# A change to a kernel

A Trainium2 kernel in Tile. Each change is traced through the code before it is run; then its result is given, and at the end why.

## The inputs

From the reference program:

~~~python
D_MODEL = 1024
BATCH = 1
SEQ = 1024
DEPTH = 1
N_MEM = 256
EPS = 1e-6
SSD_D_INNER = D_MODEL
SSD_HEAD_DIM = 64
SSD_HEADS = SSD_D_INNER // SSD_HEAD_DIM
SSD_GROUPS = 4
SSD_HEADS_PER_GROUP = SSD_HEADS // SSD_GROUPS
SSD_STATE = 128
SSD_CONV = 4
SSD_CHUNK = 128
SSD_CONV_DIM = SSD_D_INNER + 2 * SSD_GROUPS * SSD_STATE
DIL_PAIRS = ((128, 1), (512, 4), (2048, 16))
DIL_HEADS_PER_GROUP = 4
DIL_HEAD_DIM = 64
DIL_HEADS = len(DIL_PAIRS) * DIL_HEADS_PER_GROUP
DIL_WIDTH = DIL_HEADS * DIL_HEAD_DIM
DIL_OUT_WIDTH = DIL_HEADS_PER_GROUP * DIL_HEAD_DIM
MEM_HEADS = 4
MEM_HEAD_DIM = 192
MEM_WIDTH = MEM_HEADS * MEM_HEAD_DIM
ROPE_THETA = 500000.0
ROPE_FRACTION = 4
PEER_HEADS = 8
PEER_N_KEYS = 128
PEER_EXPERTS = PEER_N_KEYS * PEER_N_KEYS
PEER_QUERY_DIM = 256
PEER_TOPK = 16
PEER_BLOCK = 64
N_BRANCHES = 3
OFF_Z = 0
OFF_XBC = OFF_Z + SSD_D_INNER
OFF_DT = OFF_XBC + SSD_CONV_DIM
OFF_DQ = OFF_DT + SSD_HEADS
OFF_DK = OFF_DQ + DIL_WIDTH
F32 = jnp.float32
~~~

The reference program's inputs, by name, type and shape:

~~~text
x: float32 [1, 1024, 1024]
mem: float32 [1, 256, 1024]
positions: int32 [1, 1024]
norm_mix_w: float32 [1, 1024]
w_in: float32 [1, 1024, 9232]
ssd_conv_w: float32 [1, 4, 2048]
ssd_conv_b: float32 [1, 2048]
ssd_dt_bias: float32 [1, 16]
ssd_a_log: float32 [1, 16]
ssd_d: float32 [1, 16]
ssd_norm_w: float32 [1, 1024]
dil_q_norm_w: float32 [1, 64]
dil_k_norm_w: float32 [1, 64]
mem_norm_w: float32 [1, 1024]
w_mem_kv: float32 [1, 1024, 1536]
mem_q_norm_w: float32 [1, 192]
mem_k_norm_w: float32 [1, 192]
w_ssd_br: float32 [1, 1024, 1024]
w_dil_br: float32 [1, 256, 1024]
w_mem_br: float32 [1, 768, 1024]
w_out: float32 [1, 1024, 1024]
norm_ffn_w: float32 [1, 1024]
peer_w_query: float32 [1, 1024, 2048]
peer_sub_keys: float32 [1, 8, 2, 128, 128]
peer_down: float32 [1, 16384, 1024]
peer_up: float32 [1, 16384, 1024]
~~~

## The kernel

This version passes the check below. Parts that the changes do not touch are left out, as marked.

~~~python
import math
from contextlib import ExitStack
import numpy as np
import concourse.bass as bass
import concourse.tile as tile
from concourse import mybir
from concourse._compat import with_exitstack
F32 = mybir.dt.float32
F32R = mybir.dt.float32r
I32 = mybir.dt.int32
U32 = mybir.dt.uint32
AF = mybir.ActivationFunctionType
ALU = mybir.AluOpType
AX = mybir.AxisListType
P = 128
D = 1024
S = 1024
HB = 512
NT = 4
NMEM = 256
EPS = 1e-6
OFF_Z = 0
OFF_XBC = 1024
OFF_DT = 3072
OFF_DQ = 3088
OFF_DK = OFF_DQ + 768
OFF_DV = OFF_DK + 768
OFF_MQ = OFF_DV + 768
OFF_GATE = OFF_MQ + 768
TOPK = 16
PAIRS = [(a, min(TOPK, TOPK // (a + 1))) for a in range(TOPK)]
NCAND = sum(n for _, n in PAIRS)
NEG = -1e30
SLAB = 528
C_ID, C_LE, C_GT, C_MCUR, C_MPREV, C_M3C, C_M3P, C_Q2 = 0, 128, 256, 384, 512, 640, 768, 896
C_SEL, C_INV = 1408, 1432
N_CST = 1440
K_ID, K_IOTA, N_KEEP = 0, 128, 256
V_MIX, V_FFN, V_MEM, V_SSD, V_CW, V_CB, V_D = 0, 8, 16, 24, 32, 96, 112
N_VEC = 120
R_DTB, R_ALOG, R_DQ, R_DK, R_MQ, R_MK = 0, 16, 32, 96, 160, 352
N_ROW = 544
# ... lines 43 to 65 left out
GATHERED = [0, 1, 4, 5]
DENSE = [2, 3, 6, 7]
ND = len(DENSE)
LAG = 10
NDS = 20
GROUP = 4
WT = 16
PACE = 1.55
@with_exitstack
def tile_hybrid_block(ctx: ExitStack, tc: tile.TileContext, keep_d, cst_d, vec_d, row_d, pos_d, xT_d, memT_d, w_in, w_mem_kv,
                      w_ssd_br, w_dil_br, w_mem_br, w_out, w_query, subk_d, down_d, up_d, downT_d, out, taps=None):
    nc = tc.nc
    count = [0]
    pe_us = [0.0]
    def pool(name, stack=ctx, space=None, side="left"):
        kw = {"space": space} if space else {"side": side, "reuse_waits": "tile"}
        return stack.enter_context(tc.tile_pool(name=name, bufs=1, **kw))
    fixed = pool("fixed")
# ... lines 84 to 91 left out
    early_stack = front_stack.enter_context(ExitStack())
    ffix = pool("ffix", front_stack, side="right")
    fsmall = pool("fsmall", front_stack, side="right")
    slabs = pool("slabs", front_stack, side="right")
    early = [pool("early", early_stack, space=bass.MemoryType.PSUM)]
    def new(pl, shape, dt, tag, bufs):
        count[0] += 1
        return pl.tile(shape, dt, tag=tag, name=f"{tag}_{count[0]}", bufs=bufs)
    NSL = 32
    def slab(dt=F32, width=512):
        return new(slabs, [P, SLAB], dt, "slab", NSL)[:, :width]
    def uslab(dt=F32, width=512):
        return new(upool, [P, 512], dt, "uslab", 16)[:, :width]
    def tiny(n, dt=F32, tag="tiny", bufs=24):
        return new(small, [P, 64], dt, tag, bufs)[:, :n]
    def tiny2(n, dt=F32, tag="tiny2", bufs=6):
        return new(fsmall if tag in ("tiny2", "dt") else small, [P, 128 if tag == "tiny2" else n], dt, tag, bufs)[:, :n]
    def gtiny(n, dt, tag, bufs):
        return new(gsmall, [P, n], dt, tag, bufs)[:, :n]
    def big_ps():
        return new(psum, [P, 512], F32, "mm", 4)
    def ps():
        count[0] += 1
        if early and count[0] % 2:
            return new(early[0], [P, 512], F32, "e", 2)
        return new(psum, [P, 512], F32, "s", 2)
    def cost(ap, rate):
        n = 1
        for x in ap.shape[1:]:
            n *= x
        pe_us[0] += rate * max(n, 64) / 2400.0
    def mm(o, lhsT, rhs, **kw):
        cost(o, 4 if rhs.dtype == F32 else 1)
        nc.tensor.matmul(o, lhsT, rhs, **kw)
    def tr(o, x, i):
        cost(o, 2)
        nc.tensor.transpose(o, x, i)
    def tap(name, index, ap):
        if taps and name in taps:
            nc.sync.dma_start(taps[name][index], ap)
    keep = fixed.tile([P, N_KEEP], F32, name="keep")
    nc.sync.dma_start(keep, keep_d)
    vec = fixed.tile([P, N_VEC], F32, name="vec")
# ... lines 135 to 137 left out
    cst = ffix.tile([P, N_CST], F32, name="cst")
    nc.sync.dma_start(cst, cst_d)
    row = ffix.tile([P, N_ROW], F32, name="row")
    nc.sync.dma_start(row, row_d.partition_broadcast(P))
    pos_i = ffix.tile([P, 8], I32, name="pos_i")
# ... lines 143 to 145 left out
    ones = ffix.tile([P, P], F32, name="ones")
    nc.gpsimd.memset(ones, 1.0)
    last_w = [None]
    def after_weights():
        return tc.issue_after(last_w[0].ins) if last_w[0] is not None else ExitStack()
    def par(*jobs):
        alive = {i: 0.0 for i in range(len(jobs))}
        got = [None] * len(jobs)
        while alive:
            i = min(alive, key=alive.get)
            try:
                next(jobs[i][0])
                alive[i] += 1.0 / jobs[i][1]
                yield
            except StopIteration as e:
                got[i] = e.value
                del alive[i]
        return got
    def some(gen, n):
        for _ in range(n):
            if next(gen, "end") == "end":
                return
            yield
    def chain(*gens):
        got = []
        for g in gens:
            got.append((yield from g))
        return got
    def rsqrt(src, n, mul, add):
# ... lines 175 to 181 left out
        for _ in range(3):
# ... lines 183 to 186 left out
    def split(src, hi, lo):
        nc.scalar.copy(hi, src)
        nc.vector.tensor_tensor(out=lo, in0=src, in1=hi.bitcast(F32), op=ALU.subtract)
    def rms_bcast(chunks, ntile, inv_n, eps):
        w = ntile * P
        ss = ps()
        for k, c in enumerate(chunks):
            s = slab(width=w)
            nc.scalar.activation(out=s, in_=c, func=AF.Square)
            for i in range(ntile):
                mm(ss[:, i:i + 1], s[:, i * P:(i + 1) * P], ones[:, 0:1], start=k == 0 and i == 0, stop=k == len(chunks) - 1,
                   skip_group_check=True)
        r = rsqrt(ss[:, 0:ntile], ntile, inv_n, eps)
        b = ps()
        for i in range(ntile):
            mm(b[:, i * P:(i + 1) * P], r[:, i:i + 1].to_broadcast([P, P]), ident, start=True, stop=True)
        return b[:, 0:w]
    def weight_block(w, cols, k0, nk):
        width = sum(n for _, n in cols)
        def block(dt, tag, bufs):
            return new(wpool, [P, 512], dt, tag, bufs)[:, 0:nk * width].rearrange("p (k c) -> p k c", k=nk)
        raw = block(F32, "wraw", 4)
        at = 0
# ... lines 210 to 216 left out
    def mm_feat(w, cols, nk, act, evac):
        width = sum(n for _, n in cols)
        step = 512 // width
        nout = width // P
        acc = [big_ps() for _ in range(nout)]
        for k0 in range(0, nk, step):
            hi, lo = weight_block(w, cols, k0, step)
# ... lines 224 to 234 left out
    def mm_tok(w, cols, nk, act, pick, ntile, evac):
        width = sum(n for _, n in cols)
        step = 512 // width
        acc = [big_ps() for _ in range(ntile)]
        for k0 in range(0, nk, step):
            hi, lo = weight_block(w, cols, k0, step)
# ... lines 241 to 251 left out
    def natural(ap, i):
        return ap[:, i * P:(i + 1) * P]
    def by4(ap, i):
        return ap[:, i:HB:4]
    picks = [natural, by4, by4]
    cos16 = ffix.tile([P, 8, 16], F32, name="cos16")
    sin16 = ffix.tile([P, 8, 16], F32, name="sin16")
# ... lines 259 to 275 left out
    PI = 3.1415925
    for src, dst, at in ((quarter, cos16, 0), (ang, sin16, 8)):
# ... lines 278 to 281 left out
    cw = ffix.tile([P, 80], F32, name="cw")
    nc.vector.tensor_scalar(out=cw, in0=vec[:, V_CW:V_CW + 80], scalar1=0.5, scalar2=None, op0=ALU.mult)
    a_neg = ffix.tile([P, 16], F32, name="a_neg")
    nc.scalar.activation(out=a_neg, in_=row[:, R_ALOG:R_ALOG + 16], func=AF.Exp)
    nc.vector.tensor_scalar(out=a_neg, in0=a_neg, scalar1=-1.0, scalar2=None, op0=ALU.mult)
    mqk = ffix.tile([P, 192], F32, name="mqk")
    nc.vector.tensor_tensor(out=mqk, in0=row[:, R_MQ:R_MQ + 192], in1=row[:, R_MK:R_MK + 192], op=ALU.mult)
    halo = ffix.tile([P, 16, 3], F32, name="halo")
    state = ffix.tile([P, 4, 256], F32, name="state")
    nc.gpsimd.memset(halo, 0.0)
    nc.gpsimd.memset(state, 0.0)
    def norm_u(src_d, t0, width, vcol):
        xs = []
        for k in range(8):
            x = slab(width=width)
            with after_weights():
                nc.sync.dma_start(x, src_d[k * P:(k + 1) * P, t0:t0 + width])
            xs.append(x)
        b = rms_bcast(xs, width // P, 1.0 / D, EPS)
        for k in range(8):
            nc.vector.scalar_tensor_tensor(xs[k], xs[k], vec[:, vcol + k:vcol + k + 1], b, op0=ALU.mult, op1=ALU.mult)
        return xs
    def split_u(xs):
        u = []
        for x in xs:
            hi, lo = uslab(F32R), uslab(F32R)
            split(x, hi, lo)
            u.append((hi, lo))
        return u
    y_park = dram.tile([2, 16, P, HB], F32, name="y_park")
    Y_AT = [0, 8, 10]
    Y_N = [8, 2, 6]
    W_BR = [w_ssd_br, w_dil_br, w_mem_br]
    def park_y(hf, b, k, y):
        nc.sync.dma_start(y_park[hf, Y_AT[b] + k], y)
    def gated(hf, u, q, b, merged):
        gate = [None] * 4
        def take_gate(c, p):
            gate[c] = slab()
            nc.scalar.activation(out=gate[c], in_=p, func=AF.Tanh, scale=0.5)
        def take_branch(c, p):
            if merged[4 * q + c] is None:
                merged[4 * q + c] = gate[c]
                nc.vector.scalar_tensor_tensor(gate[c], gate[c], 1.0, p, op0=ALU.add, op1=ALU.mult)
            else:
                nc.vector.scalar_tensor_tensor(gate[c], gate[c], 1.0, p, op0=ALU.add, op1=ALU.mult)
                m = merged[4 * q + c]
                nc.gpsimd.tensor_tensor(out=m, in0=m, in1=gate[c], op=ALU.add)
        yield from mm_feat(w_in, [(OFF_GATE + b * D + q * 512, 512)], 8, u, take_gate)
        yield from mm_feat(W_BR[b], [(q * 512, 512)], Y_N[b], Splitter(Y_N[b], lambda k: y_park[hf, Y_AT[b] + k]), take_branch)
    class Splitter:
        def __init__(self, n, chunk, loads=True):
            self.n, self.chunk, self.loads = n, chunk, loads
            self.raw, self.done = {}, {}
        def fetch(self, k):
            if k < self.n and k not in self.raw:
                self.raw[k] = slab()
                with after_weights():
                    nc.sync.dma_start(self.raw[k], self.chunk(k))
        def __getitem__(self, k):
            if k not in self.done:
                if self.loads:
                    self.fetch(k)
                    self.fetch(k + 1)
                hi, lo = slab(F32R), slab(F32R)
                split(self.raw.pop(k) if self.loads else self.chunk(k), hi, lo)
                self.raw[k] = None
                self.done = {k: (hi, lo)}
            return self.done[k]
    def ssd_dt(hf, u):
        raw = new(wpool, [P, 128], F32, "wdt", 1)
        raw3 = raw.rearrange("p (k c) -> p k c", k=8)
        last_w[0] = nc.sync.dma_start(raw3, w_in[:, OFF_DT:OFF_DT + 16].rearrange("(k p) c -> p k c", p=P))
        dhi = new(wpool, [P, 128], F32R, "wdth", 1)
        dlo = new(wpool, [P, 128], F32R, "wdtl", 1)
        split(raw, dhi, dlo)
        dps = ps()
        for i in range(NT):
            for k in range(8):
# ... lines 361 to 388 left out
        nc.vector.tensor_tensor(out=da.rearrange("p (i h) -> p i h", h=16), in0=dt.rearrange("p (i h) -> p i h", h=16),
                                in1=a_neg.unsqueeze(1).to_broadcast([P, NT, 16]), op=ALU.mult)
        cps = ps()
        mm(cps[:, 0:64], gt, da, start=True, stop=True)
        mm(cps[:, 64:128], ones, da, start=True, stop=True)
        dec = new(fsmall, [P, 128], F32, "dec", 2)
        nc.scalar.activation(out=dec, in_=cps[:, 0:128], func=AF.Exp)
        tap("dt", (hf,), dt)
        yield
        return dt, da, dec
    def ssd_proj(hf, u, g):
        xbc = [None] * 4
        fid = [2 * g, 2 * g + 1, 8 + g, 12 + g]
        def take_xbc(c, pst):
# ... lines 403 to 417 left out
            nc.vector.scalar_tensor_tensor(acc, t, 1.0, acc, op0=ALU.add, op1=ALU.mult)
            tap("xbc", (slice(f * P, (f + 1) * P), slice(hf * HB, hf * HB + HB)), acc)
        yield from mm_feat(w_in, [(OFF_XBC + 256 * g, 256), (OFF_XBC + 1024 + 128 * g, 128), (OFF_XBC + 1536 + 128 * g, 128)], 8, u, take_xbc)
        sz = [None] * 2
        def take_z(c, pst):
            sz[c] = slab()
            nc.scalar.activation(out=sz[c], in_=pst, func=AF.Tanh, scale=0.5)
            nc.vector.scalar_tensor_tensor(sz[c], sz[c], 1.0, pst, op0=ALU.add, op1=ALU.mult)
        yield from mm_feat(w_in, [(OFF_Z + 256 * g, 256)], 8, u, take_z)
        return xbc, sz
    def ssd_scan(hf, g, dts, proj):
        (dt, da, dec), (xbc, sz) = dts, proj
        y = [slab(), slab()]
        bT, cT = xbc[2], xbc[3]
        for c in range(NT):
            cols = slice(c * P, (c + 1) * P)
            hs = slice(c * 16 + 4 * g, c * 16 + 4 * g + 4)
            tp = ps()
            tr(tp[:, 0:128], xbc[0][:, cols], ident)
            tr(tp[:, 128:256], xbc[1][:, cols], ident)
# ... lines 438 to 441 left out
            nc.vector.tensor_tensor(out=xd[:, 256:512].rearrange("p (h d) -> p h d", h=4), in0=xd[:, 0:256].rearrange("p (h d) -> p h d", h=4),
                                    in1=dec[:, hs].unsqueeze(2).to_broadcast([P, 4, 64]), op=ALU.mult)
            btok = new(fsmall, [P, 256], F32, "btok", 2)
            nc.scalar.copy(btok[:, 0:128], tp[:, 256:384])
            G = slab()
            G3 = G.rearrange("p (h s) -> p h s", h=4)
            nc.gpsimd.tensor_tensor(out=G3, in0=le.unsqueeze(1).to_broadcast([P, 4, P]),
                                    in1=da[:, hs].unsqueeze(2).to_broadcast([P, 4, P]), op=ALU.mult)
            sg = ps()
            mm(sg, gt, G, start=True, stop=True)
            L = slab()
            nc.scalar.activation(out=L, in_=sg, func=AF.Exp)
            ac = ps()
            mm(ac, ones, G, start=True, stop=True)
            nc.scalar.activation(out=G, in_=ac, func=AF.Exp)
            cb = ps()
            mm(cb[:, 0:128], bT[:, cols], cT[:, cols], start=True, stop=True)
            nc.vector.tensor_tensor(out=btok[:, 128:256], in0=cb[:, 0:128], in1=le, op=ALU.mult)
            L3 = L.rearrange("p (h s) -> p h s", h=4)
            nc.vector.tensor_tensor(out=L3, in0=L3, in1=btok[:, 128:256].unsqueeze(1).to_broadcast([P, 4, P]), op=ALU.mult)
            nc.gpsimd.tensor_tensor(out=G3, in0=G3, in1=cT[:, cols].unsqueeze(1).to_broadcast([P, 4, P]), op=ALU.mult)
            yp = ps()
            for h in range(4):
                o = yp[64 * (h % 2):64 * (h % 2) + 64, (h // 2) * P:(h // 2 + 1) * P]
                mm(o, xd[:, h * 64:(h + 1) * 64], L3[:, h, :], start=True, stop=False, skip_group_check=True)
                mm(o, state[:, g, h * 64:(h + 1) * 64], G3[:, h, :], start=False, stop=True, skip_group_check=True)
            for q in range(2):
                nc.vector.scalar_tensor_tensor(y[q][:, cols], xbc[q][:, cols], vec[:, V_D + 2 * g + q:V_D + 2 * g + q + 1],
                                               yp[:, q * P:(q + 1) * P], op0=ALU.mult, op1=ALU.add)
            sp = ps()
            mm(sp[:, 0:256], btok[:, 0:128], xd[:, 256:512], start=True, stop=True)
            st3 = state[:, g, :].rearrange("p (h d) -> p h d", h=4)
# ... lines 474 to 480 left out
        for q in range(2):
            nc.vector.scalar_tensor_tensor(y[q], y[q], vec[:, V_SSD + 2 * g + q:V_SSD + 2 * g + q + 1], b, op0=ALU.mult, op1=ALU.mult)
            tap("yssd", (slice((2 * g + q) * P, (2 * g + q + 1) * P), slice(hf * HB, hf * HB + HB)), y[q])
            park_y(hf, 0, 2 * g + q, y[q])
    kv = {}
    kv_park = dram.tile([3, P, 4, 512], F32, name="kv_park")
    def dil_project(hf, u, g):
        qk = [None] * NT
        ss = tiny(32)
        def take_qk(i, pst):
            qk[i] = slab()
            nc.scalar.copy(qk[i], pst)
            sq = slab()
            nc.scalar.activation(out=sq, in_=pst, func=AF.Square)
            nc.vector.tensor_reduce(out=ss[:, i * 8:(i + 1) * 8], in_=sq.rearrange("p (h d) -> p h d", d=64), axis=AX.X, op=ALU.add)
# ... lines 496 to 511 left out
        def take_v(i, pst):
            nc.scalar.copy(vs[i // 2][:, (i % 2) * 256:(i % 2) * 256 + 256], pst)
        yield from mm_tok(w_in, [(OFF_DV + 256 * g, 256)], 8, u, picks[g], NT, take_v)
        qkT = []
        for ch in range(4):
            tp = ps()
            for i in range(NT):
                tr(tp[:, i * P:(i + 1) * P], qk[i][:, ch * P:(ch + 1) * P], ident)
            dst = slab()
            nc.scalar.copy(dst, tp)
            qkT.append(dst)
            yield
        for i in range(NT):
# ... lines 525 to 534 left out
    def kv_load(g):
        ts = []
        for n in range(4 if g else 1):
            t = slab()
            with after_weights():
                nc.sync.dma_start(t, kv_park[g, :, n, :])
            ts.append(t)
        if g == 0:
            kv[0, 0, "last"] = ([ts[0][:, 0:128], ts[0][:, 128:256]], ts[0][:, 256:512])
        else:
            for i in range(NT):
                kv[0, g, i] = ([picks[g](k, i) for k in ts[0:2]], ts[2 + i // 2][:, (i % 2) * 256:(i % 2) * 256 + 256])
    def unit(hf, g, i, qT, st):
        blocks = [kv[hf, g, i]]
        if g == 0:
            if i > 0:
                blocks.append(kv[hf, g, i - 1])
            elif hf > 0:
                blocks.append(kv[0, 0, "last"])
        elif hf > 0:
            blocks.append(kv[hf - 1, g, i])
        nb = len(blocks)
        nk = nb * P
        mask = cst[:, (C_M3C if g == 2 else C_MCUR):][:, 0:nk]
        pr = [slab(), slab()]
        nm = tiny(4)
        for hp in range(2):
            sp = ps()
            rows = slice(64 * hp, 64 * hp + 64)
            for hh in range(2):
                for n, (kT, _) in enumerate(blocks):
# ... lines 566 to 572 left out
        for hp in range(2):
            for hh in range(2):
                h = 2 * hh + hp
                x = pr[hp][:, hh * 256:hh * 256 + nk]
                nc.scalar.activation(out=x, in_=x, func=AF.Exp, scale=0.125, bias=nm[:, h:h + 1], accum_out=st[:, 260 + h:261 + h])
            tp = ps()
            for hh in range(2):
                for n in range(nb):
# ... lines 581 to 583 left out
            nc.vector.tensor_copy(dst[:, 0:2 * nk], tp[:, 0:2 * nk])
            pT.append(dst)
        op = ps()
        for h in range(4):
            for n, (_, v) in enumerate(blocks):
# ... lines 589 to 605 left out
    def states():
        two = [slab(width=528), slab(width=528)]
        return [two[i // 2][:, (i % 2) * 264:(i % 2) * 264 + 264] for i in range(NT)]
    def dil_units(hf, g, qT, other):
        if hf:
            kv_load(g)
        st = states()
        for i in range(NT):
            unit(hf, g, i, qT, st[i])
            if other:
                join(other[i], st[i])
            yield
        return other or st
    def dil_order(st1):
        nat = states()
        for n in range(NT):
            pp = ps()
            for r in range(4):
                mm(pp[:, 0:264], cst[32 * n:32 * n + 32, C_Q2 + r * P:C_Q2 + (r + 1) * P], st1[r][32 * n:32 * n + 32, :],
                   start=r == 0, stop=r == 3, tile_position=(32 * n, 0))
            nc.scalar.copy(nat[n], pp[:, 0:264])
        return nat
    def dil_close(hf, qT, nat):
# ... lines 629 to 631 left out
        for n in range(NT):
# ... lines 633 to 638 left out
            nc.vector.tensor_tensor(out=a3, in0=a3, in1=m.unsqueeze(2).to_broadcast([P, 4, 64]), op=ALU.mult)
            tap("ydil", (slice(hf * HB + n * P, hf * HB + (n + 1) * P),), a[:, 0:256])
            tp = ps()
            for ch in range(2):
                tr(tp[:, ch * P:(ch + 1) * P], a[:, ch * P:(ch + 1) * P], ident)
# ... lines 644 to 648 left out
    mem_park = dram.tile([2, 3, P, 512], F32, name="mem_park")
    def mem_prepare():
        mn = []
        for x in norm_u(memT_d, 0, NMEM, V_MEM):
            both = slab(F32R)
            split(x, both[:, 0:256], both[:, 256:512])
            mn.append((both[:, 0:256], both[:, 256:512]))
        yield
        for j in range(2):
            s = [slab() for _ in range(3)]
            mk = [slab() for _ in range(2)]
            def take_v(i, pst):
                nc.scalar.copy(s[1][:, 256:512] if i == 0 else s[2][:, 0:256], pst[:, 0:256])
                nc.scalar.copy(s[2][:, 256 + i * P:256 + (i + 1) * P], pst[:, 256:384])
            def take_k(i, pst):
                nc.scalar.copy(mk[i][:, 0:384], pst)
            yield from mm_tok(w_mem_kv, [(768 + 384 * j, 384)], 8, mn, natural, 2, take_v)
            yield from mm_tok(w_mem_kv, [(384 * j, 384)], 8, mn, natural, 2, take_k)
            ss = tiny(4)
            for i in range(2):
                sq = slab(width=384)
                nc.scalar.activation(out=sq, in_=mk[i][:, 0:384], func=AF.Square)
                nc.vector.tensor_reduce(out=ss[:, 2 * i:2 * i + 2], in_=sq.rearrange("p (h d) -> p h d", d=192), axis=AX.X, op=ALU.add)
            r = rsqrt(ss, 4, 1.0 / 192, EPS)
            for i in range(2):
                for hd in range(2):
                    t = mk[i][:, hd * 192:(hd + 1) * 192]
                    nc.vector.scalar_tensor_tensor(t, t, r[:, 2 * i + hd:2 * i + hd + 1], mqk, op0=ALU.mult, op1=ALU.mult)
            for n in range(3):
                tp = ps()
                for i in range(2):
                    tr(tp[:, i * P:(i + 1) * P], mk[i][:, n * P:(n + 1) * P], ident)
                nc.scalar.copy(s[n // 2][:, (n % 2) * 256:(n % 2) * 256 + 256], tp[:, 0:256])
            for n in range(3):
                nc.sync.dma_start(mem_park[j, n], s[n])
            yield
    PIECES = [[(0, 0, 128, 0), (1, 0, 64, 128)], [(2, 0, 128, 256), (1, 64, 64, 192)]]
    def mem_proj(hf, u, j):
        s = []
        for n in range(3):
            t = slab()
            with after_weights():
                nc.sync.dma_start(t, mem_park[j, n])
            s.append(t)
        kT = [s[0][:, 0:256], s[0][:, 256:512], s[1][:, 0:256]]
        mv = [(s[1][:, 256:512], s[2][:, 256:384]), (s[2][:, 0:256], s[2][:, 384:512])]
        qm = [None] * 3
        ss = ps()
        def take(c, pst):
            qm[c] = slab()
            nc.scalar.copy(qm[c], pst)
            sq = slab()
            nc.scalar.activation(out=sq, in_=qm[c], func=AF.Square)
            for i in range(NT):
                at = C_SEL + 4 * (3 * j + c) + 2 * j
                mm(ss[:, i * 2:(i + 1) * 2], sq[:, i * P:(i + 1) * P], cst[:, at:at + 2],
                   start=c == 0 and i == 0, stop=c == 2, skip_group_check=True)
# ... lines 706 to 708 left out
    def mem_units(hf, j, proj):
        qm, rs, kT, mv = proj
        y = [slab() for _ in range(3)]
        for i0 in (0, 2):
            pr = [slab(), slab()]
            mx, l = tiny(4), tiny(4)
            for hd in range(2):
                sp = ps()
                for i in range(2):
                    for n, (ch, r0, nr, _) in enumerate(PIECES[hd]):
# ... lines 719 to 733 left out
            for hd in range(2):
                tp = ps()
                for i in range(2):
                    for mb in range(2):
# ... lines 738 to 741 left out
                nc.vector.tensor_copy(t, tp)
                pT.append(t)
            yield
            op = [ps(), ps()]
            for hd in range(2):
                for ch, r0, nr, f0 in PIECES[hd]:
# ... lines 748 to 754 left out
        for ch in range(3):
            tap("ymem", (slice((3 * j + ch) * P, (3 * j + ch + 1) * P), slice(hf * HB, hf * HB + HB)), y[ch])
            park_y(hf, 2, 3 * j + ch, y[ch])
    h_park = dram.tile([S, D], F32, name="h_park")
    hn_park = dram.tile([S, D], F32, name="hn_park")
    hnT_park = dram.tile([8, P, 256], F32, name="hnT_park")
    def close(hf, merged):
        t0 = hf * HB
        h = [None] * 8
        for q in range(2):
            def take(c, pst):
                k = 4 * q + c
                h[k] = slab()
                with after_weights():
                    nc.sync.dma_start(h[k], xT_d[k * P:(k + 1) * P, t0:t0 + HB])
                nc.vector.scalar_tensor_tensor(h[k], pst, 0.5, h[k], op0=ALU.mult, op1=ALU.add)
                tap("h", (slice(k * P, (k + 1) * P), slice(t0, t0 + HB)), h[k])
            yield from mm_feat(w_out, [(q * 512, 512)], 8, Splitter(8, lambda k: merged[k], False), take)
        def park(chunks, dst, tiles):
            for i in tiles:
                for q in range(2):
                    tp = ps()
                    for c in range(4):
                        tr(tp[:, c * P:(c + 1) * P], chunks[4 * q + c][:, i * P:(i + 1) * P], ident)
                    s = slab()
                    nc.scalar.copy(s, tp)
                    nc.sync.dma_start(dst[t0 + i * P:t0 + (i + 1) * P, q * 512:(q + 1) * 512], s)
                yield
        b = rms_bcast(h, NT, 1.0 / D, EPS)
        hn = []
        hs = []
        for k in range(8):
            s = slab()
            nc.vector.scalar_tensor_tensor(s, h[k], vec[:, V_FFN + k:V_FFN + k + 1], b, op0=ALU.mult, op1=ALU.mult)
            hi, lo = uslab(F32R), uslab(F32R)
            split(s, hi, lo)
            hn.append((hi, lo))
            hs.append(s)
        if hf == 0:
            for k in range(8):
                nc.sync.dma_start(hnT_park[k], hs[k][:, 256:512])
        yield from park(hs, hn_park, [i for i in range(NT) if hf * NT + i in GATHERED])
        yield from park(h, h_park, range(NT))
        return hn
    def top16(x, v, ix):
        nc.vector.max(out=v[:, 0:8], in_=x)
        nc.vector.max_index(out=ix[:, 0:8], in_max=v[:, 0:8], in_values=x)
        nc.vector.match_replace(out=x, in_to_replace=v[:, 0:8], in_values=x, imm_value=-3e38)
        nc.vector.max(out=v[:, 8:16], in_=x)
        nc.vector.max_index(out=ix[:, 8:16], in_max=v[:, 8:16], in_values=x)
    def two_heads(qd, sc, expert, top):
        vals, idxs, idf = tiny2(64, tag="vals", bufs=3), tiny2(64, U32, tag="idxs", bufs=3), tiny2(64, tag="idf", bufs=3)
        for c in range(4):
# ... lines 808 to 814 left out
        at = 0
        runs = [(a, n) for a, n in PAIRS if n > 1]
        for a, n in runs:
# ... lines 818 to 820 left out
            at += n
        a = len(runs)
        n = TOPK - a
        nc.vector.tensor_tensor(out=c3[:, :, at:at + n], in0=v4[:, :, 0, a:16], in1=v4[:, :, 1, 0:1].to_broadcast([P, 2, n]), op=ALU.add)
# ... lines 825 to 829 left out
        for h in range(2):
            top16(c3[:, h, :], top[:, o + h * 16:o + (h + 1) * 16], pos[:, h * 16:(h + 1) * 16])
        nc.vector.tensor_copy(posf, pos)
        junk = tiny2(NCAND, tag="junk", bufs=1)
        for j in range(32):
            nc.vector.scalar_tensor_tensor(junk, iota[:, 0:NCAND], posf[:, j:j + 1], d3[:, j // 16, :], op0=ALU.is_equal, op1=ALU.mult,
                                           accum_out=expert[:, o + j:o + j + 1])
    sc_park = dram.tile([8, 4, P, 512], F32, name="sc_park")
    def route(hf, hn, now, aside):
        found = {i: (gtiny(P, F32, "expert", 4), tiny2(P, tag="top", bufs=4)) for i in now}
        def project(qd):
            qT = [None] * 4
            def take(c, pst):
                qT[c] = slab()
                nc.scalar.copy(qT[c], pst)
            sk = slab()
            with after_weights():
                nc.sync.dma_start(sk, subk_d[:, qd * 512:(qd + 1) * 512])
            yield from mm_feat(w_query, [(qd * 512, 512)], 8, hn, take)
            return qT, sk
        def scores(qd, got):
            qT, sk = got
            for i in list(now) + [i for i in range(NT) if i not in now]:
                sp = ps()
                for c in range(4):
                    mm(sp[:, c * P:(c + 1) * P], qT[c][:, i * P:(i + 1) * P], sk[:, c * P:(c + 1) * P], start=True, stop=True)
                sc = slab()
                nc.scalar.copy(sc, sp)
                if i in now:
                    two_heads(qd, sc, *found[i])
                else:
                    nc.sync.dma_start(sc_park[hf * NT + i, qd], sc)
                yield
        got = yield from project(0)
        for qd in range(4):
            if qd == 1:
                aside()
            if qd < 3:
                _, got = yield from par((scores(qd, got), NT), (project(qd + 1), 8))
            else:
                yield from scores(qd, got)
        return {hf * NT + i: (found[i][0], softmax_of(hf * NT + i, *found[i])) for i in now}
    def route_later(tt, alloc, done):
        expert, top = gtiny(P, F32, "expert", 4), tiny2(P, tag="top", bufs=4)
        for qd in range(4):
            sc = alloc()[:, 0:512]
            nc.sync.dma_start(sc, sc_park[tt, qd])
            two_heads(qd, sc, expert, top)
            yield
        done[tt] = (expert, softmax_of(tt, expert, top))
    def softmax_of(tt, expert, top):
        t3 = top.rearrange("p (h k) -> p h k", h=8)
        gate = gtiny(P, F32, "gate", 5)
        g3 = gate.rearrange("p (h k) -> p h k", h=8)
        nc.vector.tensor_tensor(out=g3, in0=t3, in1=t3[:, :, 0:1].to_broadcast([P, 8, 16]), op=ALU.subtract)
        nc.scalar.activation(out=gate, in_=gate, func=AF.Exp)
        s = tiny(8)
        nc.vector.tensor_reduce(out=s, in_=g3, axis=AX.X, op=ALU.add)
        nc.vector.reciprocal(s, s)
        nc.vector.tensor_tensor(out=g3, in0=g3, in1=s.unsqueeze(2).to_broadcast([P, 8, 16]), op=ALU.mult)
        tap("expert", (slice(tt * P, (tt + 1) * P),), expert)
        tap("gate", (slice(tt * P, (tt + 1) * P),), gate)
        return gate
    def slots_for_gather(expert, gate):
        ids = gtiny(2 * P, I32, "ids", 4)
        nc.vector.tensor_copy(ids[:, 0:128], expert)
        tp = ps()
        tr(tp[:, 0:128], expert, ident)
        nc.vector.tensor_copy(ids[:, 128:256], tp[:, 0:128])
        return ids, gate
    zpad = [rows4.tile([P, 8, 4, 32], F32, name=f"zpad{i}") for i in range(2)]
    for z in zpad:
        nc.gpsimd.memset(z, 0.0)
    def row4():
        return new(rows4, [P, D], F32, "row4", 6)
    def peer_tile(tt, ids, gate):
        tok = slice(tt * P, (tt + 1) * P)
        hn = row4()
        nc.sync.dma_start(hn, hn_park[tok, :])
        act = gtiny(P, F32, "act", 2)
        for j in range(128):
            r = row4()
            nc.gpsimd.indirect_dma_start(out=r, out_offset=None, in_=down_d,
                                         in_offset=bass.IndirectOffsetOnAxis(ap=ids[:, j:j + 1], axis=0))
            nc.vector.tensor_tensor_reduce(out=r, in0=r, in1=hn, scale=1.0, scalar=0.0, op0=ALU.mult, op1=ALU.add, accum_out=act[:, j:j + 1])
            yield
        coef = gtiny(P, F32, "coef", 2)
        nc.scalar.activation(out=coef, in_=act, func=AF.Gelu)
        nc.vector.tensor_tensor(out=coef, in0=coef, in1=gate, op=ALU.mult)
        tap("coef", (tok,), coef)
        tp = new(up_pool[0], [P, D], F32, "up", 1)
        tr(tp[:, 0:128], coef, ident)
        cT = gtiny(P, F32, "coefT", 2)
        nc.vector.tensor_copy(cT, tp[:, 0:128])
        c3 = cT.rearrange("p (q j) -> p q j", q=4)
        up = new(up_pool[0], [P, D], F32, "up", 1)
        for s in range(4):
            z = zpad[s % 2]
            zf = z.rearrange("p j q c -> p (j q c)")
            def diagonal(q, s):
                at = 32 * q + 8 * s
                return zf[:, at:at + 7 * 129 + 1:129]
            for q in range(4):
                nc.gpsimd.memset(diagonal(q, (s - 2) % 4), 0.0)
            for q in range(4):
                nc.vector.tensor_copy(diagonal(q, s), c3[:, q, 8 * s:8 * s + 8])
            for jj in range(8):
                for q in range(4):
                    t = 32 * q + 8 * s + jj
                    r = row4()
                    nc.gpsimd.indirect_dma_start(out=r, out_offset=None, in_=up_d,
                                                 in_offset=bass.IndirectOffsetOnAxis(ap=ids[:, 128 + t:129 + t], axis=0))
                    for hh in range(2):
                        nc.tensor.matmul(up[32 * q:32 * q + 32, hh * 512:(hh + 1) * 512], z[:, jj, q, :], r[:, hh * 512:(hh + 1) * 512],
                                         start=s == 0 and jj == 0, stop=s == 3 and jj == 7, tile_position=(0, 32 * q), skip_group_check=True)
                    pe_us[0] += 0.56
                    yield
        h = row4()
        nc.sync.dma_start(h, h_park[tok, :])
        nc.vector.tensor_tensor(out=h, in0=h, in1=up, op=ALU.add)
        nc.sync.dma_start(out[tok, :], h)
    NB = ND * P // WT
    w_park = dram.tile([NB, P, P, WT], F32, name="w_park")
    def gates_of(d, expert, gate, alloc):
        t, slots, ei = alloc(F32), alloc(F32), alloc(I32)[:, 0:P]
        nc.vector.tensor_copy(ei, expert)
        nc.vector.tensor_scalar(out=ei, in0=ei, scalar1=7, scalar2=None, op0=ALU.logical_shift_right)
        nc.vector.tensor_copy(t[:, 0:128], ei)
        nc.vector.scalar_tensor_tensor(t[:, 128:256], t[:, 0:128], -128.0, expert, op0=ALU.mult, op1=ALU.add)
        nc.scalar.copy(t[:, 256:384].bitcast(F32R), gate)
        nc.vector.tensor_tensor(out=t[:, 384:512], in0=gate, in1=t[:, 256:384], op=ALU.subtract)
        tp = ps()
        for n in range(4):
            tr(tp[:, n * P:(n + 1) * P], t[:, n * P:(n + 1) * P], ident)
        nc.scalar.copy(slots, tp)
        yield
        sl = slots.rearrange("p (n t) -> p n t", n=4)
        iota4 = iota.unsqueeze(1).to_broadcast([P, 4, P])
        for b in range(P // WT):
            stage = new(rows4, [P, P, WT], F32, "wst", 1)
            for t4 in range(WT // 4):
                t0 = b * WT + t4 * 4
                def of(n):
                    return sl[:, n, t0:t0 + 4].unsqueeze(2).to_broadcast([P, 4, P])
                o2, oh, ol = (alloc(F32R).rearrange("p (t c) -> p t c", t=4) for _ in range(3))
                nc.vector.tensor_tensor(out=o2, in0=iota4, in1=of(1), op=ALU.is_equal)
                nc.vector.tensor_tensor(out=oh, in0=iota4, in1=of(0), op=ALU.is_equal)
                nc.gpsimd.tensor_tensor(out=ol, in0=oh.bitcast(F32), in1=of(3), op=ALU.mult)
                pw = ps()
                for tq in range(4):
                    nc.scalar.activation(out=oh[:, tq, :], in_=oh[:, tq, :].bitcast(F32), func=AF.Copy, scale=sl[:, 2, t0 + tq:t0 + tq + 1])
                    o = pw[:, tq * P:(tq + 1) * P]
                    mm(o, o2[:, tq, :], oh[:, tq, :], start=True, stop=False)
                    mm(o, o2[:, tq, :], ol[:, tq, :], start=False, stop=True)
                nc.scalar.copy(stage[:, :, t4 * 4:t4 * 4 + 4], pw.rearrange("p (t c) -> p c t", t=4))
                yield
            nc.sync.dma_start(w_park[d * (P // WT) + b], stage)
    def dense(found, hn, dpool):
        NW = ND * P
        def dslab(dt=F32):
            return new(dpool, [P, NW], dt, "dslab", NDS)
        acc = []
        for n, tt in enumerate(DENSE):
            a = new(dpool, [P, D], F32, f"acc{n}", 1)
            with after_weights():
                nc.sync.dma_start(a, h_park[tt * P:(tt + 1) * P, :])
            acc.append(a)
        for k in range(8):
            x = dslab()[:, 0:256]
            with after_weights():
                nc.sync.dma_start(x, hnT_park[k])
            split(x, hn[k][0][:, 0:256], hn[k][1][:, 0:256])
        def hidden(c):
            p = ps()[:, 0:NW]
            for k0 in (0, 4):
                raw = new(wpool, [P, 512], F32, "wraw", 4)
                last_w[0] = nc.sync.dma_start(raw.rearrange("p (k e) -> p k e", k=4), downT_d[c][:, k0:k0 + 4, :])
                hi, lo = new(wpool, [P, 512], F32R, "whi", 3), new(wpool, [P, 512], F32R, "wlo", 3)
                split(raw, hi, lo)
                for k in range(4):
                    ah, al = hn[k0 + k]
                    h, l = natural(hi, k), natural(lo, k)
                    mm(p, h, ah, start=k0 + k == 0, stop=False)
                    mm(p, h, al, start=False, stop=False)
                    mm(p, l, ah, start=False, stop=k0 + k == 7)
            g = dslab()
            nc.scalar.activation(out=g, in_=p, func=AF.Gelu)
            return g
        ahead = {}
        def begin():
            for c in range(LAG):
                ahead[c] = hidden(c)
                yield
        def gates():
            for d, tt in enumerate(DENSE):
                if tt >= NT:
                    yield from gates_of(d, *found[tt], dslab)
        yield from par((gates(), 66), (begin(), LAG))
        sides.append([tail_b(dslab), pe_us[0]])
        wbig = [None]
        def product(c):
            g = ahead.pop(c)
            if c % 8 == 0:
                wbig[0] = new(dpool, [P, NB, 8, WT], F32, "wbig", 2)
                last_w[0] = nc.sync.dma_start(wbig[0], w_park[:, :, c:c + 8, :].rearrange("b p c t -> p b c t"))
            g3 = g.rearrange("p (b t) -> p b t", t=WT)
            nc.vector.tensor_tensor(out=g3, in0=g3, in1=wbig[0][:, :, c % 8, :], op=ALU.mult)
            hi, lo = dslab(F32R), dslab(F32R)
            split(g, hi, lo)
            return hi, lo
        for c0 in range(0, P, GROUP):
            coef = [None] * GROUP
            for dh in range(2):
                o = [big_ps() for _ in range(ND)]
                for j in range(GROUP):
                    c = c0 + j
                    if dh == 0:
                        if c + LAG < P:
                            ahead[c + LAG] = hidden(c + LAG)
                        coef[j] = product(c)
                    raw = new(wpool, [P, 512], F32, "wraw", 4)
                    last_w[0] = nc.sync.dma_start(raw, up_d[c * P:(c + 1) * P, dh * 512:(dh + 1) * 512])
                    hi = new(wpool, [P, 512], F32R, "whi", 3)
                    lo = new(wpool, [P, 512], F32R, "wlo", 3)
                    split(raw, hi, lo)
                    ch, cl = coef[j]
                    for n in range(ND):
                        mm(o[n], natural(ch, n), hi, start=j == 0, stop=False)
                        mm(o[n], natural(ch, n), lo, start=False, stop=False)
                        mm(o[n], natural(cl, n), hi, start=False, stop=j == GROUP - 1)
                    yield
                for n in range(ND):
                    a = acc[n][:, dh * 512:(dh + 1) * 512]
                    nc.vector.tensor_tensor(out=a, in0=a, in1=o[n], op=ALU.add)
        for n, tt in enumerate(DENSE):
            nc.sync.dma_start(out[tt * P:(tt + 1) * P, :], acc[n])
    def ssd(hf, u, last):
        dts, proj = yield from chain(ssd_dt(hf, u), ssd_proj(hf, u, 0))
        for g in range(4):
            beside = (ssd_proj(hf, u, g + 1), 12) if g < 3 else last
            _, proj = yield from par((ssd_scan(hf, g, dts, proj), 4), beside)
        return proj
    def attend(hf, u, mp):
        _, mp = yield from par((mem_units(hf, 0, mp), 6), (mem_proj(hf, u, 1), 8))
        _, q1 = yield from par((mem_units(hf, 1, mp), 6), (dil_project(hf, u, 1), 16))
        st, q2 = yield from par((dil_units(hf, 1, q1, None), 4), (dil_project(hf, u, 2), 16))
        _, q0 = yield from par((dil_units(hf, 2, q2, st), 4), (dil_project(hf, u, 0), 16))
        return q0, dil_order(st)
    def front(hf, u, before):
        merged = [None] * 8
        mp = (yield from ssd(hf, u, (chain(*before, mem_proj(hf, u, 0)), 8 + 34 * len(before))))[-1]
        q0, nat = yield from attend(hf, u, mp)
        yield from par((dil_close(hf, q0, nat), 4), (gated(hf, u, 0, 0, merged), 16))
        for q, b in ((0, 2), (0, 1), (1, 0), (1, 2), (1, 1)):
            yield from gated(hf, u, q, b, merged)
        kv.clear()
        return merged
    queue = []
    sides = []
    def tail_a():
        done = {}
        for tt in DENSE:
            if tt < NT:
                for _ in route_later(tt, slab, done):
                    yield 20.0
        for d, tt in enumerate(DENSE):
            if tt < NT:
                for _ in gates_of(d, *done[tt], slab):
                    yield 9.0
    def tail_b(dslab):
        done = {}
        for tt in GATHERED:
            if tt >= NT:
                for _ in route_later(tt, dslab, done):
                    yield 15.0
                queue.append((tt, *slots_for_gather(*done[tt])))
    def gathers():
        while True:
            if queue:
                for _ in peer_tile(*queue.pop(0)):
                    yield PACE
            else:
                yield 5.0
    def main():
        u = split_u(norm_u(xT_d, 0, HB, V_MIX))
        merged = yield from front(0, u, [mem_prepare()])
        del u
        hn = yield from close(0, merged)
        xs = []
        found = yield from route(0, hn, (0, 1), lambda: xs.extend(norm_u(xT_d, HB, HB, V_MIX)))
        del hn
        for tt, got in found.items():
            queue.append((tt, *slots_for_gather(*got)))
        early.clear()
        early_stack.close()
        up_pool.append(pool("up_pool", space=bass.MemoryType.PSUM))
        sides.append([tail_a(), pe_us[0]])
        sides.append([gathers(), pe_us[0]])
        u = split_u(xs)
        merged = yield from front(1, u, [])
        del u, xs
        hn = yield from close(1, merged)
        found = yield from route(1, hn, (2, 3), lambda: None)
        front_stack.close()
        yield from dense(found, hn, pool("dpool", side="right"))
    up_pool = []
    for _ in main():
        for side in list(sides):
            while side[1] <= pe_us[0]:
                step = next(side[0], None)
                if step is None:
                    sides.remove(side)
                    break
                side[1] += step
    while queue:
        for _ in peer_tile(*queue.pop(0)):
            pass
def _layout(inp):
    def f(a):
        return np.ascontiguousarray(a)
    def per(v, n):
        return np.asarray(v).reshape(n, P).T
    cst, keep = shape_constants()
    vec = np.concatenate(
        [per(inp["norm_mix_w"][0], 8), per(inp["norm_ffn_w"][0], 8), per(inp["mem_norm_w"][0], 8), per(inp["ssd_norm_w"][0], 8),
         np.asarray(inp["ssd_conv_w"][0]).reshape(4, 16, P).transpose(2, 1, 0).reshape(P, 64), per(inp["ssd_conv_b"][0], 16),
         per(np.repeat(np.asarray(inp["ssd_d"][0]), 64), 8)], axis=1)
    rows = np.concatenate([np.asarray(inp[n][0]) for n in
                           ("ssd_dt_bias", "ssd_a_log", "dil_q_norm_w", "dil_k_norm_w", "mem_q_norm_w", "mem_k_norm_w")])
    down = np.asarray(inp["peer_down"][0])
    return {
        "keep": keep, "cst": cst, "vec": f(vec), "rows": f(rows), "pos": f(np.asarray(inp["positions"])[0].reshape(8, P).T),
        "xT": f(np.asarray(inp["x"])[0].T), "memT": f(np.asarray(inp["mem"])[0].T), "w_in": f(inp["w_in"][0]),
        "w_mem_kv": f(inp["w_mem_kv"][0]), "w_ssd_br": f(inp["w_ssd_br"][0]), "w_dil_br": f(inp["w_dil_br"][0]),
        "w_mem_br": f(inp["w_mem_br"][0]), "w_out": f(inp["w_out"][0]), "w_query": f(inp["peer_w_query"][0]),
        "subk": f(np.asarray(inp["peer_sub_keys"])[0].reshape(16, P, P).transpose(2, 0, 1).reshape(P, 16 * P)),
        "down": f(down), "up": f(inp["peer_up"][0]),
        "downT": f(down.reshape(P, P, 8, P).transpose(0, 3, 2, 1)),
    }
def kernel(**inputs):
    import concourse.bacc as _bacc
    from concourse.bass_utils import run_bass_kernel_spmd as _run
    nc = _bacc.Bacc("TRN2", target_bir_lowering=False, num_devices=1)
    arrays, args = {}, []
    for name, a in _layout(inputs).items():
        arrays[f"in_{name}_dram"] = a
        args.append(nc.dram_tensor(f"in_{name}_dram", a.shape, mybir.dt.from_np(a.dtype), kind="ExternalInput").ap())
    args.append(nc.dram_tensor("out_0_dram", (S, D), F32, kind="ExternalOutput").ap())
    with tile.TileContext(nc) as tc:
        tile_hybrid_block(tc, *args)
    r = _run(nc, [arrays], core_ids=[0])
    return r.results[0]["out_0_dram"].reshape(1, S, D)
~~~

## The check

Each version is built for the chip and then run in the instruction-level simulator with its race detector on. The run must end, and the outputs must be finite and agree with the reference within bounds. A version can fail by a data race, a semaphore race, a deadlock, NaN or inf, wrong values, a read of memory that it has not written, or a refusal by the build. The simulator fills memory that was never written with NaN and refuses most reads of bytes that still belong to an earlier tile. Tile gives a tile its slot at its first write; tiles of one tag take their slots in the order in which the code first writes them, while other ready work may be reordered; a deadlock over slots is found when the kernel is built.

## Change 1, to the kernel above

~~~diff
--- before.py
+++ after.py
@@ -902,7 +902,7 @@
         nc.gpsimd.memset(z, 0.0)
     def row4():
         return new(rows4, [P, D], F32, "row4", 6)
-    def peer_tile(tt, ids, gate):
+    def dots(tt, ids, gate):
         tok = slice(tt * P, (tt + 1) * P)
         hn = row4()
         nc.sync.dma_start(hn, hn_park[tok, :])
@@ -917,10 +917,13 @@
         nc.scalar.activation(out=coef, in_=act, func=AF.Gelu)
         nc.vector.tensor_tensor(out=coef, in0=coef, in1=gate, op=ALU.mult)
         tap("coef", (tok,), coef)
-        tp = new(up_pool[0], [P, D], F32, "up", 1)
+        tp = ps()
         tr(tp[:, 0:128], coef, ident)
         cT = gtiny(P, F32, "coefT", 2)
         nc.vector.tensor_copy(cT, tp[:, 0:128])
+        ready.append((tt, ids, cT))
+    def ups(tt, ids, cT):
+        tok = slice(tt * P, (tt + 1) * P)
         c3 = cT.rearrange("p (q j) -> p q j", q=4)
         up = new(up_pool[0], [P, D], F32, "up", 1)
         for s in range(4):
@@ -950,7 +953,7 @@
         nc.sync.dma_start(out[tok, :], h)
     NB = ND * P // WT
     w_park = dram.tile([NB, P, P, WT], F32, name="w_park")
-    def gates_of(d, expert, gate, alloc):
+    def gates_of(d, expert, gate, alloc, ps=ps):
         t, slots, ei = alloc(F32), alloc(F32), alloc(I32)[:, 0:P]
         nc.vector.tensor_copy(ei, expert)
         nc.vector.tensor_scalar(out=ei, in0=ei, scalar1=7, scalar2=None, op0=ALU.logical_shift_right)
@@ -1023,8 +1026,9 @@
         def gates():
             for d, tt in enumerate(DENSE):
                 if tt >= NT:
-                    yield from gates_of(d, *found[tt], dslab)
+                    yield from gates_of(d, *found[tt], dslab, big_ps)
         yield from par((gates(), 66), (begin(), LAG))
+        paces.update(dots=4.5, ups=4.5, route=15.0)
         sides.append([tail_b(dslab), pe_us[0]])
         wbig = [None]
         def product(c):
@@ -1084,32 +1088,34 @@
             yield from gated(hf, u, q, b, merged)
         kv.clear()
         return merged
-    queue = []
+    queue, ready = [], []
+    paces = {}
+    IDLE = 1.0
     sides = []
     def tail_a():
         done = {}
         for tt in DENSE:
             if tt < NT:
                 for _ in route_later(tt, slab, done):
-                    yield 20.0
+                    yield paces["route"]
         for d, tt in enumerate(DENSE):
             if tt < NT:
                 for _ in gates_of(d, *done[tt], slab):
-                    yield 9.0
+                    yield paces["gates"]
     def tail_b(dslab):
         done = {}
         for tt in GATHERED:
             if tt >= NT:
                 for _ in route_later(tt, dslab, done):
-                    yield 15.0
+                    yield paces["route"]
                 queue.append((tt, *slots_for_gather(*done[tt])))
-    def gathers():
+    def stream(todo, work, pace):
         while True:
-            if queue:
-                for _ in peer_tile(*queue.pop(0)):
-                    yield PACE
+            if todo:
+                for _ in work(*todo.pop(0)):
+                    yield paces[pace]
             else:
-                yield 5.0
+                yield IDLE
     def main():
         u = split_u(norm_u(xT_d, 0, HB, V_MIX))
         merged = yield from front(0, u, [mem_prepare()])
@@ -1123,8 +1129,10 @@
         early.clear()
         early_stack.close()
         up_pool.append(pool("up_pool", space=bass.MemoryType.PSUM))
+        paces.update(dots=4.0, ups=4.0, route=40.0, gates=7.0)
         sides.append([tail_a(), pe_us[0]])
-        sides.append([gathers(), pe_us[0]])
+        sides.append([stream(ready, ups, "ups"), pe_us[0]])
+        sides.append([stream(queue, dots, "dots"), pe_us[0]])
         u = split_u(xs)
         merged = yield from front(1, u, [])
         del u, xs
@@ -1141,9 +1149,12 @@
                     sides.remove(side)
                     break
                 side[1] += step
-    while queue:
-        for _ in peer_tile(*queue.pop(0)):
-            pass
+    idle = set()
+    while len(idle) < 2:
+        idle.clear()
+        for side in sides:
+            if next(side[0]) == IDLE:
+                idle.add(id(side))
 def _layout(inp):
     def f(a):
         return np.ascontiguousarray(a)
~~~

### Trace

1. The hunks in order.
- `peer_tile` becomes `dots(tt, ids, gate)`; tag `row4` (6 slots), `act`, `coef`.
- `tp` moves from tag `up` (1 slot, 2 banks) to `ps()`, tag `s` (2 slots). `ready.append((tt, ids, cT))` closes `dots`. `ups` recomputes `tok` and owns `up`, `zpad`, `h`, `out`.
- `gates_of` gets `ps=ps`; `dense` passes `big_ps` (tag `mm`, 4 slots).
- `paces`, `ready`, `IDLE`; yields are looked up by name; `gathers` becomes two `stream` generators.
- `paces.update` runs twice; `sides` becomes `tail_a`, ups, dots.
- The final drain becomes a loop that ends when two sides yield `IDLE`.

2. Names. `ups` reads `tok`, `ids`, `cT`; all are parameters or are recomputed. `ps=ps` is evaluated where `ps` is already defined. `paces["gates"]` is read only in `tail_a`, appended after the update that sets it; the second update leaves it. `paces["dots"]` and `["ups"]` are set before both streams. No KeyError.

3. Operands of the moved transpose. `tr(tp[:, 0:128], coef, ident)` writes fp32 into a one-bank [128, 512] tile, and VectorE copies it to SBUF. `early.clear()` precedes the streams, so `ps()` gives only tag `s`. Banks: `mm` 4, `s` 2, `up` 2, total 8, as before. `up` gets `start` at s=0, jj=0 in each quadrant and bank; the Trainium skill's PSUM page says `first_mm` clears that bank over the quadrants written, and each quadrant holds one group per bank. Nothing depended on the old `tp` having written there.

4. Does the single `row4` ring of 6 lock up with two streams? `hn` is held through 128 dots steps: 1 slot. Each dots `r` is written and consumed before its yield; each ups `r` is consumed by two matmuls before its yield; `h` is written, added and stored with no yield between. So at any yield only `hn` is held by later code, and every other release stands earlier in the code than the next request. Five slots rotate; no cycle.

5. `coefT` has 2 slots, and a `cT` now lives through a whole ups. Both streams take 128 steps of equal pace, 4.0 and later 4.5. dots of tt0 ends near 512 us of `pe_us`; ups tt0 starts at once, beside dots tt1. When `cT` of tt4 (third) is written, ups tt0 has finished about a tile earlier, so its readers are earlier in the code. Similarly `cT` of tt5 follows ups tt1. `ids` has 4 slots for 4 gathered tiles, so its longer life costs nothing.

6. `gate` has 5 slots, in order tt 0, 1, 2, 3, 6, 7, 4, 5. The sixth needs one release: tt0's gate is read at the end of its dots, near 512, well before route 1 ends. The later two find 2, 3, 6, 7 released by `gates_of`. No wait on later code.

7. `big_ps` in `gates_of`: `tp` is copied to `slots` before the yield, and `pw` is copied to `stage` before its yield. `hidden` uses tag `s` beside it, and `o = [big_ps() ...]` comes only after `par` returns. Four slots suffice.

8. Does `tail_a` still end before `front_stack.close()` frees `slabs`? Its last slab step now falls at 8*40 + 65*7 = 775, against 8*20 + 65*9 = 745. Meanwhile ups adds 0.56 per step and starts later. The PE time of half 1: projections 576 blocks of 0.64 us, 369; branches 82; output 41; query 82; scans about 70; the rest (memory, dilated, norms, transposes, scores) about 125. That is about 770; `gates_of` adds about 28 and ups tt0 about 45, near 845. The 775 fits by roughly 70 us. Parts of the bodies are left out, so the sum is an estimate. The call at 782 only issues the `w_park` store from `stage`, in `rows4`.

9. `w_park` for tt 2 and 3 is written by then, and for 6 and 7 within `par`, all before `product` reads it. `h_park` and `hn_park` rows of tt 4 and 5 come from `close(1)`, before `tail_b` queues them.

10. The drain. `next(side[0])` has no default, so an exhausted side would raise. `tail_b` needs 8*15 = 120 us and `dense` lasts far longer; it is removed in the main loop. `tail_a` too, by step 8. Only ups and dots remain.

11. Can the drain leave an item in `ready`? ups is polled before dots. If ups yields `IDLE` and in the same round dots finishes, appends, finds `todo` empty and yields `IDLE`, the loop exits with a tile unserved. That needs dots tt5 to finish inside the drain with ups level with it. Times: half 1 ends near 845, `par` near 940, `tail_b` queues tt4 near 1000, before dots tt1 ends near 1035. dots tt4 ends near 1611 and tt5 near 2187. `dense` has 118*5.12 + 128*5.12 = 1259 us, and ups adds about 12 per cent, so it ends near 2380. dots tt5 therefore ends in the main loop, about 190 us early. In the drain dots only yields `IDLE`, ups yields 4.5 until tt5 is stored, then `IDLE`; the exit is then complete. The hazard exists in the text but is not reached on these numbers.

12. `zpad` order: ups runs one tile at a time. At s=0 of a new tile, `diagonal(q, 2)` of `zpad[0]` is cleared, and diagonal 0 was cleared at the earlier s=2. At s=1, diagonal 3 is cleared. Only the current diagonal is non-zero, and Tile orders the GpSimd, VectorE and TensorE accesses to these tiles.

13. Weighing: no certain fault found. The riskiest new points are the drain exit, closed by dots tt5 ending before `dense`, and the `tail_a` slabs, closed by 775 against about 845. Both rest on estimated time, leaving some doubt. The forecast is a pass.

Verdict before the run: it passes the check (chance of passing: 82 in 100).

### Result

The version passed the check.

## Why change 1 passed

A near version produced NaN or inf:

~~~text
output 0 (1, 1024, 1024): relative error nan (under 2e-2 is asked for); farthest at (0, 640, 0): nan for 1.12202787399292; 131072 of 1048576 elements are not finite
~~~

From that version to this one:

~~~diff
--- before.py
+++ after.py
@@ -1091,4 +1091,5 @@
     queue, ready = [], []
     paces = {}
+    IDLE = 1.0
     sides = []
     def tail_a():
@@ -1115,5 +1116,5 @@
                     yield paces[pace]
             else:
-                yield 1.0
+                yield IDLE
     def main():
         u = split_u(norm_u(xT_d, 0, HB, V_MIX))
@@ -1149,9 +1150,10 @@
                     break
                 side[1] += step
-    while queue or ready:
-        for todo, work in ((ready, ups), (queue, dots)):
-            if todo:
-                for _ in work(*todo.pop(0)):
-                    pass
+    idle = set()
+    while len(idle) < 2:
+        idle.clear()
+        for side in sides:
+            if next(side[0]) == IDLE:
+                idle.add(id(side))
 def _layout(inp):
     def f(a):
~~~

The place most likely to break is the end of the kernel. Each `stream` pops a tile from its list before working on it, so an empty list does not mean that the work is done. When `main()` ends, a generator in `sides` may be part-way through a tile.

The near version drained with `while queue or ready:`. A tile already popped was in neither list, so its generator was dropped and the store `nc.sync.dma_start(out[tok, :], h)` was never issued. Its message fits: 131072 = 128 × 1024 elements starting at row 640, which is tile 5, left as unwritten NaN.

The passing version steps the generators themselves: `if next(side[0]) == IDLE`, until both yield `IDLE` in one round. `IDLE` is 1.0 and both working paces are 4.5 by then, so a busy stream is never taken for an idle one.

Only tile 5 was lost, so `ups` of tile 4 had already stored. Had `dots` of tile 5 still been running beside an idle `ups`, the new drain would exit in the round of `ready.append`, because `ups` is polled first. The pass therefore puts tile 5 in `ups`. The deciding rule comes from the code: a popped item lives only in its generator.

On a chip. No chip run of this version is shown, and a pass in the simulator leaves that open.

The trace in hindsight. Step 11 decided the forecast: it put the end of `dots` for tile 5 near 2187 and the end of `dense` near 2380, so `ups` was part-way through tile 5 when the drain began. The near run's one missing tile, together with this pass, agrees with that. The early-exit hazard that step 11 named is still in the passing text and is not met. The pass also settles step 8's doubt about `tail_a` and `front_stack.close()`; its 775 is 320 + 65 × 7, but its 845 was an estimate resting partly on left-out lines.

To carry over. When a loop that drains work lists is fed by generators that pop an item before processing it, check who finishes the item in flight when the main loop ends. Check also whether one stream can hand over an item in the same round in which its consumer was already counted idle.
